# A change to a kernel

A Trainium2 kernel in raw Bass. Each change is traced through the code before it is run; then its result is given, and at the end why.

## The inputs

From the reference program:

~~~python
D_MODEL = 1024
BATCH = 1
SEQ = 1024
DEPTH = 1
PLE_DIM = 256
N_HEADS = 16
N_KV_HEADS = 2
HEAD_DIM = 64
GROUP = N_HEADS // N_KV_HEADS
ATTN_WIDTH = N_HEADS * HEAD_DIM
KV_WIDTH = N_KV_HEADS * HEAD_DIM
CONV_WIDTH = D_MODEL
CONV_KERNEL = 31
WINDOW = 128
BLOCK = 128
ROPE_DIM = HEAD_DIM // 4
ROPE_THETA = 500000.0
N_BRANCH = 2
EPS = 1e-6
MAX_POS_OFFSET = 1024
COL_SIZES = (CONV_WIDTH, CONV_WIDTH, CONV_WIDTH,
             ATTN_WIDTH, KV_WIDTH, KV_WIDTH, ATTN_WIDTH,
             D_MODEL, D_MODEL)
IN_WIDTH = sum(COL_SIZES)
kernel_name = "hybrid_conformer_conv_swa_sink_gated_merge"
_drawn_inputs = setup_inputs
def setup_inputs(seed: int = 0) -> dict:
    key = jax.random.key(seed)
    ks = jax.random.split(key, 20)
    f32 = jnp.float32
    x = jax.random.normal(ks[0], (BATCH, SEQ, D_MODEL), f32)
    p = jax.random.normal(ks[1], (DEPTH, BATCH, SEQ, PLE_DIM), f32)
    offsets = jax.random.randint(ks[2], (BATCH, 1), 0, MAX_POS_OFFSET, dtype=jnp.int32)
    positions = offsets + jnp.arange(SEQ, dtype=jnp.int32)[None, :]
    w_in = jax.random.normal(ks[3], (DEPTH, D_MODEL, IN_WIDTH), f32) * D_MODEL ** -0.5
    ln_pre = 1.0 + 0.05 * jax.random.normal(ks[4], (DEPTH, D_MODEL), f32)
    ln_post = 1.0 + 0.05 * jax.random.normal(ks[5], (DEPTH, D_MODEL), f32)
    w_dw = jax.random.normal(ks[6], (DEPTH, CONV_KERNEL, CONV_WIDTH), f32) * CONV_KERNEL ** -0.5
    b_dw = 0.02 * jax.random.normal(ks[7], (DEPTH, CONV_WIDTH), f32)
    conv_ln_g = 1.0 + 0.05 * jax.random.normal(ks[8], (DEPTH, CONV_WIDTH), f32)
    conv_ln_b = 0.02 * jax.random.normal(ks[9], (DEPTH, CONV_WIDTH), f32)
    w_pw = jax.random.normal(ks[10], (DEPTH, CONV_WIDTH, CONV_WIDTH), f32) * CONV_WIDTH ** -0.5
    sinks = 0.5 * jax.random.normal(ks[11], (DEPTH, N_HEADS), f32)
    w_br_conv = jax.random.normal(ks[12], (DEPTH, CONV_WIDTH, D_MODEL), f32) * CONV_WIDTH ** -0.5
    w_br_attn = jax.random.normal(ks[13], (DEPTH, ATTN_WIDTH, D_MODEL), f32) * ATTN_WIDTH ** -0.5
    w_out = jax.random.normal(ks[14], (DEPTH, D_MODEL, D_MODEL), f32) * D_MODEL ** -0.5
    w_ple_gate = jax.random.normal(ks[15], (DEPTH, D_MODEL, D_MODEL), f32) * D_MODEL ** -0.5
    w_ple_proj = jax.random.normal(ks[16], (DEPTH, PLE_DIM, D_MODEL), f32) * PLE_DIM ** -0.5
    return {"x": x, "p": p, "positions": positions, "w_in": w_in, "ln_pre": ln_pre,
            "ln_post": ln_post, "w_dw": w_dw, "b_dw": b_dw, "conv_ln_g": conv_ln_g,
            "conv_ln_b": conv_ln_b, "w_pw": w_pw, "sinks": sinks, "w_br_conv": w_br_conv,
            "w_br_attn": w_br_attn, "w_out": w_out, "w_ple_gate": w_ple_gate,
            "w_ple_proj": w_ple_proj}
def setup_inputs(seed=0):
    import zlib
    import numpy as np
    out = dict(_drawn_inputs(seed))
    spreads = {}
    factors = {'conv_ln_b': 4.323, 'sinks': 8.0}
    for name, (base, spread) in spreads.items():
        noise = np.random.default_rng([zlib.crc32(name.encode()), seed]).standard_normal(out[name].shape)
        drawn = base * np.exp(spread * noise) if base else spread * noise
        out[name] = __import__('jax').numpy.asarray(drawn.astype(out[name].dtype))
    for name, factor in factors.items():
        out[name] = (out[name] * factor).astype(out[name].dtype)
    return out
~~~

## The kernel

This version passes the check below. Parts that the changes do not touch are left out, as marked.

~~~python
from contextlib import ExitStack
import concourse.bass as bass
from concourse import mybir
F32 = mybir.dt.float32
F32R = mybir.dt.float32r
I32 = mybir.dt.int32
U32 = mybir.dt.uint32
ALU = mybir.AluOpType
ACT = mybir.ActivationFunctionType
AX_X = mybir.AxisListType.X
P = 128
D = 1024
S = 1024
KT = D // P
HALF = 512
PLE_KT = 2
TAPS = 31
# ... lines 18 to 32 left out
K_TILE, V_TILE = 4, 5
# ... lines 34 to 41 left out
PAIRS = KT // 2
KP = KT // 2
P1, P2, P6, Q5, P7, Q3, P4 = range(7)
GLU, VAL, GCONV, GATTN = range(4)
EARLY = [(GLU, 1), (VAL, 1), (GCONV, 0), (GCONV, 1), (GLU, 2), (VAL, 2), (GCONV, 2), (GCONV, 3), (GLU, 3), (VAL, 3)]
EARLY += [(GATTN, i) for i in range(PAIRS)]
ORDER = (P1, Q5, P6, P2, P7, Q3, P4)
PLACE = {n: idx for idx, n in enumerate(ORDER)}
EARLY_PRODUCTS = 7 * len(EARLY)
EARLY_LAST = EARLY_PRODUCTS - 7
VALUES = {s: c for c, s in enumerate(s for s, (kind, _) in enumerate(EARLY) if kind == VAL)}
# ... lines 53 to 59 stand in the diff
SEQ += [(G, i, n) for i in range(2) for n in range(P6, P4 + 1)]
SEQ += [(G, i, n) for i in range(2, PAIRS) for n in range(7)]
AT = {product: b for b, product in enumerate(SEQ)}
PRODUCTS = len(SEQ)
LAST_PAIR = PRODUCTS - 7
KEEPS = {product: c for c, product in enumerate(x for x in SEQ if x[2] in (P1, P6, Q5, P7))}
HIGHS = {part: c for c, part in enumerate((
    ("a11", 0), ("a11", 1), ("a11", 2), ("a22", 0), ("a12", 0), ("s2", 0), ("a11", 3), ("s1", 0), ("s3", 0), ("s4", 0),
    ("a12", 3), ("s2", 3), ("s1", 3), ("s3", 3), ("a22", 3), ("s4", 3)))}
LOWS = {part: c for c, part in enumerate((
    ("a11", 0), ("a11", 1), ("a11", 2), ("a22", 0), ("a12", 0), ("s2", 0), ("a11", 3), ("s1", 0), ("a12", 3), ("s2", 3),
    ("s1", 3), ("s3", 0), ("s3", 3), ("s4", 0), ("a22", 3), ("s4", 3)))}
SUMS = {part: c for c, part in enumerate((
# ... lines 73 to 78 left out
COL = {name: 8 * j for j, name in enumerate(("ln_pre", "ln_post", "ln_g", "ln_b", "b_dw"))}
COL_TAPS = 40
COL_INV = COL_TAPS + KT * TAPS
COL_SGN = COL_INV + 1
NCOL = COL_SGN + 1
def build(nc, dram):
    with ExitStack() as ctx:
        def sem(name):
            return ctx.enter_context(nc.semaphore(name))
        KB = 1024
        start = (nc.sbuf_base + 31) // 32 * 32
        RA, RB, RC, RD, RE = (start + 32 * KB * j for j in range(5))
        W = start + 160 * KB
        GB = W + 24 * KB
        def at(name, shape, dt, offset):
            return nc.alloc_sbuf_tensor_at(name, [P] + shape, dt, offset=offset)
# ... lines 95 to 128 left out
        block_raw = at("block_raw", [7, HALF], F32, GB + 24 * KB - 192)
        early_raw = at("early_raw", [7, HALF], F32, GB + 24 * KB - 192)
        early_rest = at("early_rest", [HALF], F32, GB + 14 * KB)
        v_last = at("v_last", [P], F32, GB + 24 * KB - 192)
# ... lines 133 to 148 left out
        w_second = at("w_second", [KT * P], F32, GB + 24 * KB - 192)
        tanh_t = at("tanh_t", [S], F32, GB)
        diag_hi = at("diag_hi", [NB, P], F32R, GB)
        diag_lo = at("diag_lo", [NB, P], F32R, GB + 4 * KB)
        var_hi = at("var_hi", [S], F32R, GB + 4 * KB)
        post_hi = at("post_hi", [HALF], F32R, GB)
        x_ring = at("x_ring", [4, HALF], F32, GB + 4 * KB)
        ring = at("ring", [2, S], F32, GB + 4 * KB)
# ... lines 157 to 162 stand in the diff
        sums = at("sums", [S], F32, GB + 16 * KB)
        sums_lo = at("sums_lo", [S], F32R, GB + 16 * KB)
        sums_hi = at("sums_hi", [S], F32R, RE + 16 * KB)
        ident = at("ident", [P], F32, GB + 20 * KB)
        ones = at("ones", [P], F32R, GB + 20 * KB + 512)
        mixed = at("mixed", [P], F32, GB + 21 * KB)
        upper_q = at("upper_q", [P], F32, GB + 21 * KB + 512)
# ... lines 170 to 181 stand in the diff
        small += 8 * NB
        assert small <= GB + 24 * KB - 192 and GB + 38 * KB - 192 <= nc.sbuf_usable_end
        psg = ctx.enter_context(nc.psum_tensor("psg", [P, 2, S], F32))
        psb = ctx.enter_context(nc.psum_tensor("psb", [P, 4, HALF], F32))
        consts_loaded = sem("consts_loaded")
        ident_loaded = sem("ident_loaded")
        masks_loaded = sem("masks_loaded")
# ... lines 189 to 201 left out
        ps_free = [sem("ps_free0"), sem("ps_free1")]
# ... lines 203 to 206 left out
        vec = sem("vec")
# ... lines 208 to 229 left out
        conv_done = sem("conv_done")
# ... lines 231 to 269 left out
        early_made = sem("early_made")
        early_kept = sem("early_kept")
        early_read = sem("early_read")
        early_tanh = sem("early_tanh")
# ... lines 274 to 276 left out
        u_made = sem("u_made")
# ... lines 278 to 296 left out
        end_tanh = sem("end_tanh")
        stored = sem("stored")
        XT, XR, PT, WALL, WPAIR, COLS, CONST, POS, SINKS, OUT = (dram[n] for n in (
# ... lines 300 to 307 stand in the diff
        QUARTER = HALF // 2
        LAST_P = 2 * NB - 1
        def gate_bank(p):
# ... lines 311 to 323 left out
        def col(name, k):
            return cols[:, k + COL[name]:k + COL[name] + 1]
        class Chain:
            def __init__(self, eng, s):
                self.eng, self.s, self.base, self.n = eng, s, 0, 0
            def step(self, ins):
                ins.then_inc(self.s, 1)
                self.n += 1
            def wait(self):
                self.eng.wait_ge(self.s, self.base + self.n)
            def enter(self, i, per, first=0):
                self.before, self.per = self.base + self.n, per
                self.base, self.n = (i - first) * per + self.before, 0
# ... lines 337 to 393 left out
        def from_slot(eng, b):
            if b < 6:
                eng.wait_ge(tile_done, H0 - 1 + KT + (b >= 3))
            else:
                eng.wait_ge(product_made, slot_before(b) + 1)
# ... lines 399 to 407 left out
        def from_early_slot(eng, b):
            if b < 6:
                eng.wait_ge(tile_done, K_TILE - 1 + KT + (b >= 3))
            else:
                eng.wait_ge(early_made, early_slot_before(b) + 1)
# ... lines 413 to 419 left out
        def from_memory(eng, s):
            eng.wait_ge(early_loaded[s % 2], (16, 32)[s % 2] * (s // 2 + 1))
        def early_source(s, n):
            return early_block(s, {P1: 0, P2: 2, Q5: 0, P6: 0, P7: 1, Q3: 3, P4: 2}[n])
        def early_bank(s, n):
            return psg_banks[:, {P2: 1, Q5: 2, Q3: 2}.get(n, 3 * (s % 2)), :]
        def early_quarter(n):
            return ((0, upper), (1, lower), (1, upper), (0, lower))[n]
# ... lines 428 to 434 stand in the diff
            else:
                eng.wait_ge(early_tanh, 4 * TANHS[s] + 4)
        def ring_free(eng, s, row):
            if s - 1 in VALUES:
                eng.wait_ge(u_made, 4 * VALUES[s - 1] + 4)
            elif s - 1 in SPILLS:
                eng.wait_ge(spilled[row], 16 * SPILLS[s - 1] + 16)
# ... lines 442 to 446 left out
        def _(sp):
# ... lines 448 to 459 left out
            for c in range(NB):
                if c == 2:
                    sp.dma_start(wp_raw[:, 1, :], WALL[:, 1, :]).then_inc(wp_loaded[1], 16)
                if c == 4:
                    sp.dma_start(ident[:], CONST[:, 0, :]).then_inc(ident_loaded, 16)
# ... lines 465 to 467 left out
            sp.dma_start(cols[:], COLS).then_inc(consts_loaded, 16)
            for k in range(KT):
                sp.dma_start(conv[:, k, :], XT[:, k, :]).then_inc(x_loaded[k], 16)
# ... lines 471 to 477 stand in the diff
                if s >= 2:
                    sp.wait_ge(early_split_lo, 7 * (s - 1))
                if s % 2 == 0:
# ... lines 481 to 486 left out
            def pack(j):
                n, c = pack_of(j)
                sp.wait_ge(ps_free[j % 2], (Q0 + j) // 2 + 5)
# ... lines 490 to 499 left out
            sp.wait_ge(early_made, EARLY_LAST)
            load_tile(K_TILE)
# ... lines 502 to 506 left out
            sp.wait_ge(early_made, EARLY_PRODUCTS)
            load_tile(Q0 + 1)
            sp.wait_ge(ps_free[0], K_TILE // 2 + 5)
# ... lines 510 to 524 left out
                    sp.dma_start(kdup[half * HD:half * HD + ROT, g, :], packs[0][ROT * g:ROT * g + ROT, :]).then_inc(k_dup, 16)
            sp.wait_ge(unpacked[0], 96)
            sp.wait_ge(k_dup, 128)
            for j in range(3, 6):
# ... lines 529 to 534 stand in the diff
            def load_block(b):
                g, i, n = SEQ[b]
                if b >= 7:
                    sp.wait_ge(pair_lo, b - 6)
                if n in (P1, P2, Q3):
                    source = WPAIR[:, {P1: 0, P2: 2, Q3: 3}[n], len(EARLY) + PAIRS * g + i, :]
                else:
                    sp.wait_ge(sums_made, 128 * (g + 1))
                    source = WSUM[:, {Q5: 0, P6: 1, P7: 2, P4: 3}[n], PAIRS * g + i, :]
                sp.dma_start(block_raw[:, b % 7, :], source).then_inc(block_loaded[b % 7], 16)
# ... lines 545 to 548 left out
            for b in range(PRODUCTS):
                load_block(b)
                if b == AT[G, 0, P4] + 3:
                    sp.wait_ge(merged_spilled[0], 16 * (KT // 2))
                    sp.wait_ge(merged_spilled[1], 16 * (KT // 2))
                    sp.wait_ge(product_made, AT[F, 3, P4] + 1)
# ... lines 555 to 585 left out
        def _(pe):
# ... lines 587 to 600 left out
            def first_pair():
# ... lines 602 to 605 left out
                for slot, k, n in order:
                    w, r = kinds[n]
                    if (k, n) == (0, 0):
                        pe.wait_ge(w_hi_ready, PLE_STEPS + 1 + slot)
                        pe.wait_ge(ps_free[slot], KT // 2)
# ... lines 611 to 622 left out
            def tile(a2, j, rhs_hi, rhs_lo, ready=None, halves=(0, 1), beside=None):
                pe.wait_ge(w_lo_ready, a2 * 2 + (j + PLE_STEPS + 1))
                pe.wait_ge(ps_free[j], a2 + 4)
# ... lines 626 to 630 left out
            def late_pair(first, rhs_hi, rhs_lo, ready, half):
# ... lines 632 to 634 left out
                for slot, k in order:
                    if k == 0:
                        pe.wait_ge(w_lo_ready, first + slot + PLE_STEPS + 1)
                        pe.wait_ge(ps_free[slot], first // 2 + 4)
# ... lines 639 to 694 left out
            for n in range(WARM_UP):
                nc.tensor.matmul(psb[:, 0, 0:P], ones[:].bitcast(F32), ones[:].bitcast(F32), start=True, stop=True)
# ... lines 697 to 711 left out
            pe.wait_ge(ps_free[0], 1)
            ple_tile(3)
            pe.wait_ge(w_lo_ready, 2)
            pe.wait_ge(ps_free[1], 1)
# ... lines 716 to 718 left out
            pe.wait_ge(ps_free[1], 2)
# ... lines 720 to 723 left out
                if n == 0:
                    broadcast((1, 2))
            pe.wait_ge(ple_free, 2)
# ... lines 727 to 733 stand in the diff
                else:
                    at_s = {P6: 0, Q5: 1, P7: 2, Q3: 3}[n]
                    a_hi, a_lo = early_hi[:, at_s, :, :], early_lo[:, at_s, :, :]
                bank = early_bank(s, n)
                pe.wait_ge(early_split_lo, b + 1)
                if s == 0 and n == P1:
                    pe.wait_ge(ps_free[0], K_TILE // 2 + 4)
                if s == 0 and n == Q5:
                    pe.wait_ge(ps_free[1], K_TILE // 2 + 4)
                if s == 0 and n in (Q5, P6, P7, Q3):
# ... lines 744 to 757 stand in the diff
                        mm = nc.tensor.matmul(bank, pair_w[:, at_w, w, k * P:(k + 1) * P], r[:, k, :],
                                              start=(not onto and k == 0 and m == 0), stop=(k == KP - 1 and m == 2),
                                              skip_group_check=onto)
                mm.then_inc(early_made, 1)
            first_pair()
            tile(1, 0, h_hi, h_lo)
            tile(1, 1, h_hi, h_lo)
# ... lines 765 to 771 stand in the diff
            main_read(pe, len(EARLY) - 1)
            tile(K_TILE // 2, 1, h_hi, h_lo)
            def turn_values(k):
                if k != 2:
                    return
                pe.wait_ge(ps_free[1], 4 + V_TILE // 2 + 1)
# ... lines 778 to 784 left out
            def scores(p, jp):
                n, g = divmod(p, 2)
                i = 2 * p + jp
                if p == 0 and jp == 0:
                    pe.wait_ge(conv_done, KT)
# ... lines 790 to 835 left out
            def half_evicted(p):
# ... lines 837 to 839 left out
                else:
                    pe.wait_ge(ps_free[n % 2], (C0 + n) // 2 + 5)
# ... lines 842 to 936 left out
            def seventh(g, i, n):
                b = AT[g, i, n]
                onto = n in (P6, P7, Q3, P4)
# ... lines 940 to 1000 left out
        def _(pool):
# ... lines 1002 to 1085 left out
            own.wait()
            nc.gpsimd.tensor_scalar(cos_t[:], cos_t[:], -2.0, 1.0, ALU.mult, ALU.add).then_inc(trig_ready, 1)
            nc.gpsimd.tensor_scalar(sin_t[:], sin_t[:], cols[:, COL_SGN:COL_SGN + 1], None, ALU.mult).then_inc(trig_ready, 1)
# ... lines 1089 to 1113 left out
        def _(act):
# ... lines 1115 to 1122 left out
            def read_out(a2, j):
                act.wait_ge(ps_free[j], a2 + 5)
            def split_high(dst, k, src, scale=1.0):
                settled()
                nc.scalar.activation(dst[:, k, :], src, ACT.Copy, scale=scale).then_inc(hi_ready, 1)
            def spill(dst, slot):
                act.dma_start(dst, ring[:, slot, :]).then_inc(spilled[slot], 16)
# ... lines 1130 to 1142 left out
            def square_rows(c):
                act.wait_ge(row_loaded[c], 16)
                nc.scalar.activation(x_rows[:, c, :], x_rows[:, c, :], ACT.Square,
                                     accum_out=sq_sums[:, c:c + 1]).then_inc(rows_squared, 1)
# ... lines 1147 to 1172 left out
            nc.scalar.activation(tanh_t[:], psg[:, 0, :], ACT.Tanh, scale=0.5).then_inc(ps_free[0], 1)
# ... lines 1174 to 1179 left out
            act.wait_ge(ps_free[1], KT // 2 + 1)
            nc.scalar.activation(tanh_t[:], psg[:, 0, :], ACT.Tanh, scale=0.5).then_inc(ps_free[0], 1)
            def early_high(b):
                s, n = b // 7, ORDER[b % 7]
                from_early_slot(act, b)
                if n in (P1, P2, Q3):
                    from_memory(act, s)
                else:
                    act.wait_ge(early_summed, 4 * s + {Q5: 1, P7: 2, P6: 3, P4: 4}[n])
                nc.scalar.activation(pair_w[:, early_slot(b), 0, :], early_source(s, n), ACT.Copy).then_inc(early_split_hi, 1)
# ... lines 1190 to 1207 stand in the diff
                nc.scalar.activation(place, source, ACT.Tanh, scale=0.5).then_inc(early_tanh, 1)
            def early_spill(s, row):
                kind, i = EARLY[s]
                act.wait_ge(early_tanh, 4 * TANHS[s] + 4)
                spill(GATES[:, i + KP * row + (2 * KT if kind == GCONV else 0), :], row)
            def early_events(s, n):
# ... lines 1214 to 1220 stand in the diff
                        early_tanh_of(s, 2)
                        early_tanh_of(s, 3)
                if n == P4 and s in SPILLS:
# ... lines 1224 to 1227 left out
            for b in range(6, EARLY_PRODUCTS):
# ... lines 1229 to 1231 left out
                if b == EARLY_LAST + 4:
                    high(K_TILE // 2 - 1, 2)
# ... lines 1234 to 1236 left out
            act.wait_ge(early_made, EARLY_PRODUCTS)
            nc.scalar.activation(w_hi[:, 1, :], w_second[:], ACT.Copy).then_inc(w_hi_ready, 1)
            product_done(K_TILE // 2, 0)
            nc.scalar.activation(k_raw[:], psg[:, 0, :], ACT.Copy).then_inc(ps_free[0], 1)
            high(K_TILE // 2, 2)
            product_done(K_TILE // 2, 1)
            nc.scalar.activation(v_t[:], psg[:, 1, :], ACT.Copy).then_inc(ps_free[1], 1)
            def query_tile(j):
                product_done((Q0 + j) // 2, j % 2)
                settled()
                nc.scalar.activation(qo[:, j, :], psg[:, j % 2, :], ACT.Copy).then_inc(ps_free[j % 2], 1)
# ... lines 1248 to 1296 left out
            def gate_half(p):
# ... lines 1298 to 1308 left out
                nc.scalar.activation(gate_val[:], gate_bank(p), ACT.Copy).then_inc((half_free, ps_free[n % 2])[h], 1)
# ... lines 1310 to 1366 left out
            def c_high(k):
                act.wait_ge(ln_full, k + 1)
                settled()
                dst, src = ((c_hi[:, 0, k, :], conv[:, k, 0:HALF]) if k < KP else
# ... lines 1371 to 1385 left out
            def keep(g, i, n):
                act.wait_ge(product_made, AT[g, i, n] + 1)
                if n == P1 and (g, i) == (G, 1):
                    dst = kept_second[:]
                else:
                    dst = {P1: kept[:, 0, :], P6: kept[:, 1, :], Q5: kept_q5[:], P7: kept[:, 0, :]}[n]
# ... lines 1392 to 1554 left out
        def _(dve):
            own = Chain(dve, vec)
            stt = nc.vector.scalar_tensor_tensor
            def product_done(a2, j):
                dve.wait_ge(tile_done, a2 * 2 + (j + KT + 1))
            def low(step, slot):
                dve.wait_ge(w_hi_ready, step + 1)
                nc.vector.tensor_tensor(w_lo[:, slot, :], w_raw[:, slot, :], w_hi[:, slot, :].bitcast(F32),
                                        ALU.subtract).then_inc(w_lo_ready, 1)
            def tile_low(t):
                low(t + PLE_STEPS, t % 2)
            def split_low(dst, hi, k, src, count, scale=1.0):
                dve.wait_ge(hi_ready, count)
                stt(dst[:, k, :], src, scale, hi[:, k, :].bitcast(F32), ALU.mult, ALU.subtract).then_inc(lo_ready, 1)
            def variance(n, c=slice(0, NB)):
                dve.wait_ge(msq_done, n - 2)
                nc.vector.tensor_scalar(mean_sq[:, c], psb[:, 2, c], 1.0 / D, EPS, ALU.mult, ALU.add).then_inc(msq_ready, 1)
            def sums_in_parts(hi, part):
                own.step(nc.vector.tensor_copy(hi, sums[:, part]))
                own.wait()
                nc.vector.tensor_tensor(sums_lo[:, part], sums[:, part], hi.bitcast(F32), ALU.subtract).then_inc(parts_ready, 1)
            def root_step(part, guess, step):
                own.step(nc.vector.tensor_tensor(step, guess, guess, ALU.mult))
                own.wait()
                own.step(stt(step, step, -0.5, sums[:, part], ALU.mult, ALU.mult))
                own.wait()
                own.step(stt(guess, step, 1.5, guess, ALU.add, ALU.mult))
                own.wait()
            def start_root(count, source, part, guess, step):
                dve.wait_ge(bcast_done, count)
                own.step(nc.vector.tensor_scalar(sums[:, part], source, 1.0 / D, EPS, ALU.mult, ALU.add))
                own.wait()
                own.step(nc.vector.tensor_scalar(guess.bitcast(I32), sums[:, part].bitcast(I32), -0.5, ROOT_SEED,
                                                 ALU.mult, ALU.add))
                own.wait()
                root_step(part, guess, step)
            def variance_of_rows(c):
                dve.wait_ge(rows_squared, c.stop)
                nc.vector.tensor_scalar(mean_sq[:, c], sq_sums[:, c], 1.0 / D, EPS, ALU.mult, ALU.add).then_inc(msq_ready, 1)
            def diagonal(n, c=slice(0, NB), hi=diag_hi, lo=diag_lo, at=0):
# ... lines 1595 to 1602 left out
                own.wait()
                own.step(nc.vector.tensor_tensor(rstd_lo[:, c], rstd[:, c], rstd_hi[:, c].bitcast(F32), ALU.subtract))
                own.wait()
# ... lines 1606 to 1609 left out
            nc.vector.tensor_tensor(wp_lo[:, 0, 0:FIRST], wp_raw[:, 0, 0:FIRST], wp_hi[:, 0, 0:FIRST].bitcast(F32),
                                    ALU.subtract).then_inc(w_first_lo, 1)
            for n, (k, part) in enumerate(P_PARTS):
                if n == 2:
                    dve.wait_ge(w_hi_ready, 1)
                    nc.vector.tensor_tensor(wp_lo[:, 0, FIRST:], wp_raw[:, 0, FIRST:], wp_hi[:, 0, FIRST:].bitcast(F32),
                                            ALU.subtract).then_inc(w_lo_ready, 1)
                dve.wait_ge(p_hi_ready, n + 1)
                nc.vector.tensor_tensor(p_lo[:, k, part], p_raw[:, k, part], p_hi[:, k, part].bitcast(F32),
                                        ALU.subtract).then_inc(p_lo_ready, 1)
# ... lines 1620 to 1627 left out
            nc.vector.tensor_tensor(wp_lo[:, 1, :], wp_raw[:, 1, :], wp_hi[:, 1, :].bitcast(F32),
                                    ALU.subtract).then_inc(w_lo_ready, 1)
# ... lines 1630 to 1641 left out
            def norm_column(k):
                dve.wait_ge(x_loaded[k], 16)
                stt(conv[:, k, :], conv[:, k, :], col("ln_pre", k), banks01, ALU.mult, ALU.mult).then_inc(full_ready, 1)
# ... lines 1645 to 1652 left out
            for k in range(2, KT):
                if k + 1 < KT:
                    norm_column(k + 1)
                low_column(k)
# ... lines 1657 to 1663 stand in the diff
                            0: (s1, s2, ALU.subtract), 3: (s4, s2, ALU.add)}[n]
                dve.wait_ge(lo_ready, KT)
                dve.wait_ge(early_s_made, made)
                nc.vector.tensor_tensor(sum_of(n), a, b, op).then_inc(early_s_made, 1)
            def early_row_low(n, made):
                dve.wait_ge(early_s_hi, made)
                nc.vector.tensor_tensor(early_lo[:, n], sum_of(n), early_hi[:, n].bitcast(F32), ALU.subtract).then_inc(early_s_ready, 1)
            def plain_input(q):
                product_done(q, 1)
                dve.wait_ge(ps_free[0], KT // 2 + q + 1)
# ... lines 1674 to 1676 left out
                stt(into, tanh_t[:], 1.0, psg[:, 1, :], ALU.add, ALU.mult).then_inc(ps_free[1], 1)
# ... lines 1678 to 1686 left out
            for made, n in enumerate((1, 2, 0, 3)):
                early_row_low(n, made + 1)
            def conv_steps():
                for q in range(KT):
# ... lines 1691 to 1720 stand in the diff
                for _ in range(n):
                    next(steps, None)
            def early_take(s, n):
                kind, i = EARLY[s]
                row, half = early_quarter(n)
                dve.wait_ge(early_made, 7 * s + PLACE[(P2, P7, Q3, P4)[n]] + 1)
                if kind == VAL:
                    place = conv[:, i + KP * row, half]
                    dve.wait_ge(early_tanh, 4 * TANHS[s - 1] + 4)
# ... lines 1730 to 1752 stand in the diff
                    if n == Q3:
# ... lines 1754 to 1765 stand in the diff
                dve.wait_ge(packed[n], loaded)
                dve.wait_ge(trig_ready, 2)
                dve.nop(nofuse=True)
                own.step(nc.vector.stream_shuffle(rotated, t, swap))
                own.wait()
                own.step(nc.vector.tensor_tensor(rotated, rotated, sin_t[0:rows, columns], ALU.mult))
                own.step(nc.vector.tensor_tensor(t, t, cos_t[0:rows, columns], ALU.mult))
                own.wait()
                nc.vector.tensor_tensor(t, t, rotated, ALU.add).then_inc(rope_done, 1)
            def rope_in_place(j, columns, before, kept=None, rotated=None):
                dve.wait_ge(ps_free[j % 2], (Q0 + j) // 2 + 5)
                t, rotated = qo[:, j, columns], rtmp[:, columns] if rotated is None else rotated
                kept = work[:, columns] if kept is None else kept
# ... lines 1779 to 1781 left out
                own.wait()
                own.step(nc.vector.stream_shuffle(rotated, t, swap))
                own.wait()
                own.step(nc.vector.tensor_tensor(rotated, rotated, sin_t[:, columns], ALU.mult))
                own.step(nc.vector.tensor_tensor(kept, t, cos_t[:, columns], ALU.mult))
# ... lines 1787 to 1795 stand in the diff
            def heads(ap, n):
                return ap.rearrange("p (a q) -> p a q", a=1).to_broadcast([P, n, P])
            def maxima(p, jp):
# ... lines 1799 to 1802 left out
                if n == 0:
                    four_scores = probs[g][:, 4 * jp:4 * jp + 4, :]
                    stt(four_scores, heads(upper_q[:], 4), NEG, score_banks(jp)[:, :, P:], ALU.mult, ALU.add).then_inc(prev_used, 1)
# ... lines 1806 to 1811 left out
            def with_sinks(p):
                g8 = slice(8 * (p % 2), 8 * (p % 2) + 8)
                own.wait()
                own.step(stt(smax[:, g8], smax[:, g8], SCALE, sinks[:, g8], ALU.mult, ALU.max))
                own.wait()
                own.step(nc.vector.tensor_scalar(nmax[:, g8], smax[:, g8], -1.0, None, ALU.mult))
                own.wait()
                nc.vector.tensor_tensor(esink[:, g8], sinks[:, g8], smax[:, g8], ALU.subtract).then_inc(max_ready, 1)
            def normalise(p):
# ... lines 1821 to 1824 left out
                own.wait()
                own.step(nc.vector.reciprocal(rden[:, g8], denom[:, g8]))
                own.wait()
# ... lines 1828 to 1842 left out
            def gate_half(p):
# ... lines 1844 to 1849 left out
                else:
                    dve.wait_ge(ps_free[n % 2], (C0 + n) // 2 + 5)
                stt(ring[:, n % 2, half], tanh_t[:, half], 1.0, gate_val[:], ALU.add, ALU.mult).then_inc(gated, 1)
            def value_steps(first, last):
# ... lines 1854 to 1856 left out
                nc.vector.tensor_tensor(vstep[upper_half, first:last, :], vmix[upper_half, first:last, :],
                                        vmix[upper_half, first + 1:last + 1, :], ALU.subtract).then_inc(vstep_ready, 1)
                nc.vector.tensor_tensor(vstep[lower_half, first:mid, :], vmix[lower_half, first + 2:mid + 2, :],
                                        vmix[lower_half, first + 1:mid + 1, :], ALU.subtract).then_inc(vstep_ready, 1)
                if last == NB - 1:
                    nc.vector.tensor_tensor(vstep[lower_half, NB - 2, :], v_last[lower_half], vmix[lower_half, NB - 1, :],
                                            ALU.subtract).then_inc(vstep_ready, 1)
            for p in range(2 * NB):
# ... lines 1865 to 1891 left out
                if p == 14:
                    dve.wait_ge(sums_hi_ready, 1)
                    nc.vector.tensor_tensor(sums_lo[:], sums[:], sums_hi[:].bitcast(F32), ALU.subtract).then_inc(sums_lo_ready, 1)
# ... lines 1895 to 1899 left out
            def centre(c):
                dve.wait_ge(mean_done, 1)
                stt(conv[:, c, :], banks01, -1.0 / D, conv[:, c, :], ALU.mult, ALU.add).then_inc(centred, 1)
# ... lines 1903 to 1941 left out
            def c_low(k):
                dve.wait_ge(hi_ready, k + (2 * KT + 1))
                blocks, row, src = ((0, k, conv[:, k, 0:HALF]) if k < KP else
# ... lines 1945 to 1972 left out
            def take(g, i, n):
                gi = PAIRS * g + i
                row, half = ((0, upper), (1, lower), (1, upper), (0, lower))[n]
# ... lines 1976 to 1982 left out
                source = quarter[:]
# ... lines 1984 to 1993 left out
                else:
                    source = product_bank(g, i, P4)
# ... lines 1996 to 2207 left out
def kernel(x, p, positions, w_in, ln_pre, ln_post, w_dw, b_dw, conv_ln_g, conv_ln_b,
# ... lines 2209 to 2232 left out
    taps = np.asarray(w_dw)[0].reshape(TAPS, KT, P).transpose(2, 1, 0).reshape(P, KT * TAPS)
# ... lines 2234 to 2236 left out
    cols = np.concatenate([per_tile(a) for a in (ln_pre, ln_post, conv_ln_g, conv_ln_b, b_dw)] +
# ... lines 2238 to 2251 left out
    dram = {n: nc.dram_tensor(n, SHAPES[n], mybir.dt.from_np(a.dtype), kind="ExternalInput").ap() for n, a in arrays.items()}
    dram["gates"] = nc.dram_tensor("gates", [P, 3 * KT, S], F32, kind="Internal").ap()
    dram["w_sums"] = nc.dram_tensor("w_sums", [P, 4, 2 * PAIRS, HALF], F32, kind="Internal").ap()
    dram["merged"] = nc.dram_tensor("merged", [P, KT, S], F32, kind="Internal").ap()
    dram["ple"] = nc.dram_tensor("ple", [P, KT, S], F32, kind="Internal").ap()
    dram["outT"] = nc.dram_tensor("outT", [P, KT, S], F32, kind="ExternalOutput").ap()
# ... lines 2258 to 2261 left out
~~~

## The check

Each version is built for the chip and then run in the instruction-level simulator with its race detector on. The run must end, and the outputs must be finite and agree with the reference within bounds. A version can fail by a data race, a semaphore race, a deadlock, NaN or inf, wrong values, a read of memory that it has not written, or a refusal by the build. The simulator fills memory that was never written with NaN and refuses most reads of bytes that still belong to an earlier tile.

## Change 1, to the kernel above

~~~diff
--- before.py
+++ after.py
@@ -53,7 +53,9 @@
 TANHS = {s: c for c, s in enumerate(s for s, (kind, _) in enumerate(EARLY) if kind != VAL)}
 SPILLS = {s: c for c, s in enumerate(s for s, (kind, _) in enumerate(EARLY) if kind in (GCONV, GATTN))}
 CONV_ROWS = (0, 4, 1, 5, 2, 6, 3, 7)
-EARLY_MEANS = {4: 0, 6: 1, 8: 2, 10: 3}
+EARLY_MEANS = {4: 0, 6: 1, 8: 2, 11: 3}
+OTHER_TAPS = {P1: 4, Q5: 4, P6: 3, P2: 4, P7: 3, Q3: 2, P4: 4}
+VAL_TAPS = {P1: 4, Q5: 3, P6: 3, P2: 3, P7: 1, Q3: 1, P4: 3}
 F, G = range(2)
 SEQ = [(F, i, n) for i in range(PAIRS) for n in range(7)]
 SEQ += [(G, 0, P1), (G, 0, P2), (G, 1, P1), (G, 1, P2)]
@@ -157,6 +159,8 @@
         work = at("work", [S], F32, GB + 12 * KB)
         square = at("square", [HALF], F32, GB + 14 * KB)
         kept = at("kept", [2, HALF], F32, GB)
+        fir_sum = at("fir_sum", [HALF], F32, GB)
+        fir_taps = at("fir_taps", [KT, 16], F32, GB + 21 * KB)
         kept_q5 = at("kept_q5", [HALF], F32, GB + 12 * KB)
         quarter = at("quarter", [HALF], F32, GB + 14 * KB)
         kept_second = at("kept_second", [HALF], F32, GB + 16 * KB)
@@ -170,12 +174,12 @@
         cols = at("cols", [NCOL], F32, GB + 22 * KB)
         small = GB + 22 * KB + 4 * ((NCOL + 7) // 8 * 8)
         names = {}
-        for name, n in (("half_g", KT), ("half_b", KT), ("mean_sq", 8), ("rstd", 8), ("expo", 8), ("sq_sums", 8), ("sinks", 16),
+        for name, n in (("half_g", KT), ("half_b", KT), ("two_b", KT), ("mean_sq", 8), ("rstd", 8), ("expo", 8), ("sq_sums", 8), ("sinks", 16),
                         ("smax", 16), ("nmax", 16), ("esink", 16), ("denom", 16), ("rden", 16)):
             names[name] = at(name, [n], F32, small)
             small += 4 * n
-        half_g, half_b, mean_sq, rstd, expo, sq_sums = (names[n] for n in (
-            "half_g", "half_b", "mean_sq", "rstd", "expo", "sq_sums"))
+        half_g, half_b, two_b, mean_sq, rstd, expo, sq_sums = (names[n] for n in (
+            "half_g", "half_b", "two_b", "mean_sq", "rstd", "expo", "sq_sums"))
         sinks, smax, nmax, esink, denom, rden = (names[n] for n in ("sinks", "smax", "nmax", "esink", "denom", "rden"))
         rstd_hi = at("rstd_hi", [NB], F32R, small)
         rstd_lo = at("rstd_lo", [NB], F32, small + 4 * NB)
@@ -300,8 +304,11 @@
             "xT", "x_rows", "pT", "weights", "w_pairs", "cols", "masks", "positions", "sinks_b", "outT"))
         GATES, PLE, MERGED, WSUM = dram["gates"], dram["ple"], dram["merged"], dram["w_sums"]
         banks01 = psb[:, 0:2, :].rearrange("p b s -> p (b s)")
-        def conv_sums(n):
-            return psb[:, 2 * n:2 * n + 2, :].rearrange("p b s -> p (b s)")
+        def fir_bank(n):
+            return psb[:, n, :]
+        def by_parity(row):
+            both = row.rearrange("p (m e) -> p m e", e=2)
+            return both[:, :, 0], both[:, :, 1]
         def score_banks(jp):
             return psb[:, 2 * jp:2 * jp + 2, :].rearrange("p b (h k) -> p (b h) k", h=2)
         psg_banks = psg[:].rearrange("p slot (b c) -> p (slot b) c", b=2)
@@ -428,7 +435,12 @@
         def kept_at(s, n):
             return 3 * s + {P1: 1, Q5: 2, P6: 3}[n]
         def early_read_by(s, n):
-            return 3 * s + n + 1
+            return 2 * s + n
+        def first_read(eng, s):
+            if s in VALUES:
+                eng.wait_ge(u_made, 4 * VALUES[s] + 1)
+            else:
+                eng.wait_ge(early_tanh, 4 * TANHS[s] + 1)
         def main_read(eng, s):
             if s in VALUES:
                 eng.wait_ge(u_made, 4 * VALUES[s] + 4)
@@ -471,7 +483,6 @@
                 spill_ple(k)
             load_weights(PLE_STEPS + 2, 0, PLE_STEPS + 1)
             load_weights(PLE_STEPS + 3, 1, PLE_STEPS + 2)
-            sp.dma_start(mixed[:], CONST[:, 1, :]).then_inc(masks_loaded, 16)
             sp.dma_start(upper_q[:], CONST[:, 2, :]).then_inc(masks_loaded, 16)
             sp.dma_start(sinks[:], SINKS).then_inc(masks_loaded, 16)
             for s in range(len(EARLY)):
@@ -529,6 +540,8 @@
                 pack(j)
                 load_tile(Q0 + 4 + j)
             unpack(1)
+            sp.wait_ge(conv_done, KT)
+            sp.dma_start(mixed[:], CONST[:, 1, :]).then_inc(masks_loaded, 16)
             with sp.Fori(C0 // 2 + 1, H0 // 2) as i:
                 for j in range(2):
                     load_weights(i * 2 + (PLE_STEPS + j), j, i * 2 + (j + 1))
@@ -727,7 +740,7 @@
             ple_tile(7)
             def early_product(s, n):
                 b = 7 * s + PLACE[n]
-                onto = n in (P6, P7, Q3, P4)
+                onto = n in (P2, P6, P7, Q3, P4)
                 if n in (P1, P2, P4):
                     rows, half = {P1: (slice(0, KP), upper), P2: (slice(KP, KT), upper), P4: (slice(KP, KT), lower)}[n]
                     a_hi, a_lo = h_hi[:, rows, half], h_lo[:, rows, half]
@@ -744,14 +757,12 @@
                     pe.wait_ge(early_s_ready, {Q5: 1, P6: 3, P7: 3, Q3: 4}[n])
                 if s >= 2 and n == P1:
                     main_read(pe, s - 2)
-                if s >= 1 and n == P2:
-                    pe.wait_ge(early_read, early_read_by(s - 1, 0))
                 if s >= 1 and n == Q5:
                     pe.wait_ge(early_read, early_read_by(s - 1, 2))
                 if n == P4:
                     pe.wait_ge(early_read, early_read_by(s, 1))
                 elif onto:
-                    pe.wait_ge(early_kept, kept_at(s, {P6: P1, P7: P6, Q3: Q5}[n]))
+                    pe.wait_ge(early_kept, kept_at(s, {P2: P1, P6: P1, P7: P6, Q3: Q5}[n]))
                 at_w = early_slot(b)
                 for k in range(KP):
                     for m, (w, r) in enumerate(((0, a_hi), (1, a_hi), (0, a_lo))):
@@ -765,7 +776,7 @@
             for s in range(len(EARLY)):
                 for n in ORDER:
                     early_product(s, n)
-            pe.wait_ge(early_read, early_read_by(len(EARLY) - 1, 0))
+            first_read(pe, len(EARLY) - 1)
             main_read(pe, len(EARLY) - 2)
             tile(K_TILE // 2, 0, h_hi, h_lo)
             pe.wait_ge(early_read, early_read_by(len(EARLY) - 1, 2))
@@ -1190,18 +1201,22 @@
             def early_keep(s, n):
                 act.wait_ge(early_made, 7 * s + PLACE[n] + 1)
                 if n == P1 and s == 0:
+                    act.wait_ge(ps_free[0], K_TILE // 2 + 4)
+                elif n == P1:
+                    first_read(act, s - 1)
+                elif n == P6 and s == 0:
                     act.wait_ge(ps_free[1], K_TILE // 2 + 4)
                 elif s > 0:
-                    act.wait_ge(early_read, early_read_by(s - 1, {P1: 0, Q5: 1, P6: 2}[n]))
-                dst = {P1: kept[:, 0, :], P6: kept[:, 1, :], Q5: kept_q5[:]}[n]
+                    act.wait_ge(early_read, early_read_by(s - 1, {Q5: 1, P6: 2}[n]))
+                dst = {P1: early_bank(s, P2), P6: kept[:, 1, :], Q5: kept_q5[:]}[n]
                 nc.scalar.activation(dst, early_bank(s, n), ACT.Copy).then_inc(early_kept, 1)
             def early_tanh_of(s, n):
                 row, half = early_quarter(n)
                 place = ring[:, row, half]
-                if n == 3:
-                    act.wait_ge(early_made, 7 * s + PLACE[P4] + 1)
+                if n in (0, 3):
+                    act.wait_ge(early_made, 7 * s + PLACE[(P2, P4)[n // 3]] + 1)
                     ring_free(act, s, row)
-                    source = early_bank(s, P4)
+                    source = early_bank(s, (P2, P4)[n // 3])
                 else:
                     act.wait_ge(early_read, early_read_by(s, n))
                     source = place
@@ -1214,7 +1229,7 @@
                 if n in (P1, Q5, P6):
                     early_keep(s, n)
                 if s in TANHS:
-                    if n == P7:
+                    if n == P2:
                         early_tanh_of(s, 0)
                     if n == P4:
                         early_tanh_of(s, 1)
@@ -1657,7 +1672,12 @@
             taps = cols[:, COL_TAPS:COL_TAPS + KT * TAPS]
             own.step(nc.vector.tensor_scalar(taps, taps, 0.5, None, ALU.mult))
             own.step(nc.vector.tensor_scalar(half_g[:], cols[:, COL["ln_g"]:COL["ln_g"] + KT], 0.5, None, ALU.mult))
+            own.step(nc.vector.tensor_scalar(two_b[:], cols[:, COL["b_dw"]:COL["b_dw"] + KT], 2.0, None, ALU.mult))
             own.step(nc.vector.tensor_scalar(half_b[:], cols[:, COL["ln_b"]:COL["ln_b"] + KT], 0.5, None, ALU.mult))
+            by_row = taps.rearrange("p (i j) -> p i j", j=TAPS)
+            own.wait()
+            own.step(nc.vector.tensor_copy(fir_taps[:, :, 0], by_row[:, :, 0]))
+            own.step(nc.vector.tensor_tensor(fir_taps[:, :, 1:], by_row[:, :, 1::2], by_row[:, :, 2::2], ALU.add))
             def early_row_sum(n, made):
                 s2, s1, s3, s4 = (sum_of(j) for j in range(4))
                 a, b, op = {1: (s3, s1, ALU.subtract), 2: (s2, s3, ALU.subtract),
@@ -1691,30 +1711,51 @@
                     i = CONV_ROWS[q]
                     def tap(shift):
                         return cols[:, COL_TAPS + i * TAPS + PAD - shift:COL_TAPS + i * TAPS + PAD - shift + 1]
+                    def both(shift):
+                        return fir_taps[:, i, 15 - shift:16 - shift]
                     out = conv[:, i, :]
                     row = sums[:] if q == 0 else out
-                    sums_of = (conv_sums(0), conv_sums(1))
+                    even, odd = by_parity(row)
+                    out_even, out_odd = by_parity(out)
+                    of_even, of_odd, of_sum = (fir_bank(n) for n in range(3))
                     if q < 2:
                         dve.wait_ge(ps_free[1], KT // 2 + q + 1)
                     else:
                         dve.wait_ge(u_made, 4 * (q // 2))
                     if q > 0:
                         dve.wait_ge(conv_done, q)
-                    own.step(nc.vector.tensor_scalar(sums_of[1][:, 1:], row[:, 0:S - 1], tap(1), col("b_dw", i), ALU.mult, ALU.add))
+                    own.wait()
+                    own.step(nc.vector.tensor_scalar(of_even[:, 1:], even[:, 0:HALF - 1], tap(2), col("b_dw", i), ALU.mult, ALU.add))
                     yield
-                    own.step(nc.vector.tensor_scalar(sums_of[0][:, 2:], row[:, 0:S - 2], tap(2), None, ALU.mult))
+                    own.step(nc.vector.tensor_scalar(of_odd, odd, tap(1), None, ALU.mult))
                     yield
-                    for shift in range(3, TAPS):
-                        dst = sums_of[shift % 2][:, shift:]
-                        dve.wait_ge(vec, own.base + own.n - 1)
-                        own.step(stt(dst, row[:, 0:S - shift], tap(shift), dst, ALU.mult, ALU.add))
-                        yield
-                    own.wait()
-                    own.step(nc.vector.tensor_scalar(out[:, 0:1], row[:, 0:1], tap(0), col("b_dw", i), ALU.mult, ALU.add))
-                    own.step(stt(out[:, 1:], row[:, 1:], tap(0), sums_of[1][:, 1:], ALU.mult, ALU.add))
+                    if q == 0:
+                        dve.wait_ge(ps_free[1], KT // 2 + 2)
+                    own.step(nc.vector.tensor_tensor(fir_sum[:], even, odd, ALU.add))
                     yield
                     own.wait()
-                    nc.vector.tensor_tensor(out[:, 2:], out[:, 2:], sums_of[0][:, 2:], ALU.add).then_inc(conv_done, 1)
+                    own.step(nc.vector.tensor_scalar(of_sum, fir_sum[:], both(0), two_b[:, i:i + 1], ALU.mult, ALU.add))
+                    yield
+                    for k in range(1, 16):
+                        chains = [(of_even, even, k + 1, tap(2 * k + 2))] if k < 15 else []
+                        chains += [(of_odd, odd, k, tap(2 * k + 1))] if k < 15 else []
+                        chains += [(of_sum, fir_sum[:], k, both(k))]
+                        for acc, source, shift, weight in chains:
+                            dve.wait_ge(vec, own.base + own.n - 2)
+                            own.step(stt(acc[:, shift:], source[:, 0:HALF - shift], weight, acc[:, shift:], ALU.mult, ALU.add))
+                            yield
+                    own.wait()
+                    own.step(nc.vector.tensor_scalar(out_even[:, 0:1], even[:, 0:1], tap(0), col("b_dw", i), ALU.mult, ALU.add))
+                    own.step(stt(out_even[:, 1:], even[:, 1:], tap(0), of_even[:, 1:], ALU.mult, ALU.add))
+                    yield
+                    own.wait()
+                    own.step(nc.vector.tensor_tensor(out_odd, of_sum, out_even, ALU.subtract))
+                    yield
+                    own.wait()
+                    own.step(nc.vector.tensor_tensor(out_even[:, 1:], out_even[:, 1:], of_odd[:, 0:HALF - 1], ALU.add))
+                    yield
+                    own.wait()
+                    nc.vector.tensor_tensor(out_odd, out_odd, of_odd, ALU.subtract).then_inc(conv_done, 1)
                     yield
             steps = conv_steps()
             def taps(n):
@@ -1730,23 +1771,23 @@
                 else:
                     place = ring[:, row, half]
                     ring_free(dve, s, row)
-                if n < 3:
-                    dve.wait_ge(early_kept, kept_at(s, (P1, Q5, P6)[n]))
-                    a, b, op = ((early_bank(s, P2), kept[:, 0, :], ALU.add), (kept_q5[:], early_bank(s, P7), ALU.subtract),
-                                (early_bank(s, Q3), kept[:, 1, :], ALU.subtract))[n]
-                    nc.vector.tensor_tensor(place, a, b, op).then_inc(early_read, 1)
+                if n in (1, 2):
+                    dve.wait_ge(early_kept, kept_at(s, (None, Q5, P6)[n]))
+                    a, b = ((kept_q5[:], early_bank(s, P7)), (early_bank(s, Q3), kept[:, 1, :]))[n - 1]
+                    nc.vector.tensor_tensor(place, a, b, ALU.subtract).then_inc(early_read, 1)
                     source = place
                 else:
-                    source = early_bank(s, P4)
+                    source = early_bank(s, (P2, P4)[n // 3])
                 if kind == VAL:
-                    if n < 3:
+                    if n in (1, 2):
                         dve.wait_ge(early_read, early_read_by(s, n))
                     stt(place, ring[:, row, half], 1.0, source, ALU.add, ALU.mult).then_inc(u_made, 1)
             taps(2)
             plain_input(1)
+            taps(2)
             for s, (kind, i) in enumerate(EARLY):
                 for n in ORDER:
-                    if n == P2:
+                    if n == P2 and kind == VAL:
                         early_take(s, 0)
                     if n == P7:
                         early_take(s, 1)
@@ -1754,12 +1795,7 @@
                         early_take(s, 2)
                     if n == P4 and kind == VAL:
                         early_take(s, 3)
-                    if n == P2:
-                        taps(1 if kind == VAL else 2)
-                    elif n == Q3:
-                        taps(0 if kind == VAL else 1 + s % 2)
-                    else:
-                        taps(2)
+                    taps((VAL_TAPS if kind == VAL else OTHER_TAPS)[n])
             swap = [p ^ 8 for p in range(32)]
             def rope(n, rows, columns, loaded):
                 t, rotated = packs[n][0:rows, columns], rtmp[0:rows, columns]
@@ -1787,9 +1823,9 @@
                 own.wait()
                 own.step(nc.vector.tensor_tensor(t[0:ROT], kept[0:ROT], rotated[0:ROT], ALU.add))
                 nc.vector.tensor_tensor(t[HD:HD + ROT], kept[HD:HD + ROT], rotated[HD:HD + ROT], ALU.add).then_inc(last_roped, 1)
-            taps(48)
+            taps(80)
             rope(0, P, slice(0, S), 128)
-            taps(TAPS * KT)
+            taps(52 * KT)
             rope(1, 96, slice(0, S), 96)
             rope_in_place(KT - 2, slice(0, S), 0)
             dve.wait_ge(masks_loaded, 48)
~~~

### Trace

1. Hunks in order.
 - `EARLY_MEANS` key 10 becomes 11; tables `OTHER_TAPS` and `VAL_TAPS` are new.
 - `fir_sum` at GB (2 KB) and `fir_taps` at GB+21 KB (8x16 fp32, 512 B).
 - `two_b` joins the small area, 32 B.
 - `conv_sums` becomes `fir_bank` and `by_parity`.
 - `early_read_by` becomes `2s+n`; `first_read` is new.
 - The `mixed` load moves behind `conv_done >= KT`.
 - PE: P2 becomes `onto`; its waits change.
 - ACT: P1 is kept into P2's bank; tanh 0 reads PSUM directly.
 - DVE: convolution rewritten by parity, `early_take` changed, tap counts changed.

2. Space. `fir_taps` covers GB+21 KB to GB+21 KB+512, exactly the bytes of `mixed`; `upper_q` starts at GB+21 KB+512, so there is no overlap. The small area: NCOL = 40+248+2 = 290, padded to 296, so `small` starts at GB+22 KB+1184 B. Names: three of 8, then 5 of 8 in all (mean_sq, rstd, expo, sq_sums included): half_g, half_b, two_b, mean_sq, rstd, expo, sq_sums = 7x32 = 224; six of 16 = 384. That gives 1792. Then `small += 8*NB` with NB = 8 adds 64: 1856. The limit is 2048-192 = 1856. The assert is `<=`, so it holds exactly, if no other growth stands between; the hunk prints that area whole up to the left-out-free `small += 8 * NB`.

3. `mixed` against `fir_taps`. The load waits `conv_done >= KT` = 8, and the last `both` read precedes the last `conv_done` increment on DVE by `own.wait()` steps. Does anything wait on `masks_loaded` by a partial value? `dve.wait_ge(masks_loaded, 48)` is the total of three. Other users, for instance a PE or DVE use of `mixed`, are in left-out lines. Deadlock question: SP sits at `conv_done >= 8` after `unpack(1)`, and following loads are the Fori weights. DVE before finishing the taps: `taps(80)`, `rope(0)`, `taps(52*KT)`. `rope(0)` needs `packed[0]`, issued earlier. Does the rope by DVE precede `unpack`? `unpack(1)` presumably waits on `rope_done`, and rope(1) comes after `taps(52*KT)` without needing SP beyond the packs. So the SP wait adds no cycle on printed lines.

4. Generator yields per q. Two for the first pair, one fir_sum, one of_sum: 4. The k loop: 14x3+1 = 43. Then out_even, out_odd, out_even+odd, final: 4. Total 51. `52*KT` = 416 exceeds 408, so the generator is exhausted.

5. Arithmetic. Let e[m]=x[2m], o[m]=x[2m+1]. Output even y[2m] = sum over j of w[2j]e[m-j] + w[2j+1]o[m-1-j]; y[2m+1] = sum w[2j]o[m-j] + w[2j+1]e[m-j]. of_even holds b + sum over j>=1 of w[2j]e[m-j]: tap(2) with shift 1, then k=1 gives shift 2 tap(4), and k=14 gives shift 15 tap(30). of_odd: tap(1) shift 0, k gives tap(2k+1), k=14 gives tap(29). of_sum: (e+o) with weight w[2j]+w[2j+1] at shift j, 0..15, with 2b. `both(shift)` is `fir_taps[i, 15-shift]`. tap(s) is column PAD-s with PAD = 30 (TAPS-1, since tap(30) must be column 0). fir_taps[0] = column 0 = tap(30), so both(15) = w30; fir_taps[j] = columns 2j-1 and 2j = tap(31-2j)+tap(30-2j); j=15 gives tap(1)+tap(0) = both(0); correct. `by_row[:, :, 1::2]` counts 15 columns and 2::2 counts 15; matches 1:.
 Then A = w-even*e + b = out_even; of_sum - A = w_e*o + w_o*e + w_o*o + b; subtracting of_odd (w_o*o) leaves y odd. out_even[1:] += of_odd[0:511]. All correct. of_even[:,0] is never written, but only `1:` is read, and stt at shift 2 touches only `2:`.

6. In-place hazards. With q>0, out is row. out_even[0:1] and [1:] overwrite even, after all chains by `own.wait()`. out_odd overwrites odd; of_sum and fir_sum no longer read odd. `fir_sum` read by chain. Good. For q=0 row is `sums`, out is `conv`.
 Chain spacing: the wait is `own.n-2`. With three chains per k, the previous write to the same accumulator is three steps back; the wait for n-2 completions covers it. First k=1: steps so far of_even(n=1), of_odd(2), fir_sum(3), own.wait, of_sum(4). k=1 of_even waits for 2: its predecessor is 1. of_odd: n=5, waits 3, covers 2. of_sum: n=6, waits 4, covers 4. At k=15 of_sum only: predecessor is of_sum of k=14, immediately previous; n-2 does not cover it. Order at k=14: of_even, of_odd, of_sum; then k=15: of_sum. With n steps issued, of_sum k=14 is step n itself; the wait is for n-2. So is the k=15 stt reading `of_sum[15:]` unordered with the k=14 write?

7. Check of that edge. The counter `vec` also counts other own.steps interleaved (none inside `early_take`, which increments `early_read` or `u_made`). `own.base + own.n - 2` with n = total steps leaves steps n-1 and n possibly unfinished. `if k < 15 else []` empties both side chains at k=15, so the consecutive steps are stt(of_sum, k=14) and stt(of_sum, k=15), with `acc[:, 14:]` written and `acc[:, 15:]` read and written. Between them is only a `yield`. Could an intervening DVE instruction with its own wait close it? After the yield, code such as `early_take` or nothing intervenes, in `taps(52*KT)` nothing does: the generator is drained straight through. For the q's drained there, the two are back to back. The Trainium skill's VectorE page says the pipeline drain does not make a same-engine read-after-write safe; this pair needs a wait or an explicit drain. The old code waited `own.n - 1` for two alternating chains, consistent with that requirement.

8. At what q does the drain run back to back? Taps before `taps(80)`: 4 + per s, OTHER sum 25 or VAL sum 18. With 14 EARLY entries, 3 VAL: 11x25+54 = 329, +4 = 333; +80 = 413 exceeds 408. So all are consumed by `taps(80)`, with 75 steps left, reaching back to step 333: q=6 ends at 357. Both q=6's k=15 (in q at step 47, global 353) and q=7's fall in `taps(80)`, consecutive. Even in q=0 groups of up to four steps place the pair adjacent often. The race is therefore certain to be present in issue order.

9. PSUM banks 0-2 of psb: `fir_bank(2)` is bank 2; the old code used all four, so ownership shrinks. All three are DVE only here; stt of_sum reads one PSUM tensor and one SBUF tensor, legal. `out_odd = of_sum - out_even` likewise has one PSUM input.

10. Early pipeline. P1's copy goes to P2's bank (1) before P2, which accumulates without start. Bits: bank 1 was set by an earlier matmul on that bank (the psg[0] upper half by tile work), and no `start` intervenes for P2, so accumulation lands. ACT waits `first_read(s-1)` for the drain, PE waits `early_kept` for P1. `early_read_by(s,n)` with n in {1,2}: increments two per s, so 2s+1 and 2s+2; consistent. `fir_sum` at GB shares `kept[:,0]`, which P1 no longer uses, and `tanh_t`; the first write waits `ps_free[1] >= KT//2+2`, raised by plain_input(1), the last shown tanh_t reader. No deadlock there: `taps(2)` precedes plain_input(1), the fir_sum comes after.

11. Weighing. The values, space and bank hand-offs hold on printed lines. The k=15 step reads and rewrites `of_sum` with its k=14 write only covered to n-2, and the neighbours are on one engine with no other wait. The race detector is expected to report two unordered accesses to psb bank 2 on the first q. Forecast: data race.

Verdict before the run: it fails with a data race (chance of passing: 6 in 100).

### Result

The version failed with a data race.

~~~text
RaceCondition: Single-core race (core 0)
READ(psb) without proper synchronization with prior op WRITE(psb) which is DVE instruction #112, but this READ is only synchronized with DVE instructions through #110.
Prior Instruction I-8773 : DVE TensorScalarPtr wait:S[vec]>=53 out=[dt.float32@psb_set+1038:[[2048, 128], [1, 498]]] in=[dt.float32@fir_sum_118_set:[[512, 128], [1, 498]], dt.float32@fir_taps_119_set+1:[[128, 128], [1, 1]], dt.float32@psb_set+1038:[[2048, 128], [1, 498]]] op0=AluOpType.mult reverse0=False op1=AluOpType.add reverse1=False apply_transpose=False is_tensor_scalar_addr=False is_scalar_tensor_tensor=True is_tensor_tensor_scan=False negate_second_output=False  update:S[vec]++1
Current Instruction I-8775 : DVE TensorScalarPtr wait:S[vec]>=54 out=[dt.float32@psb_set+1039:[[2048, 128], [1, 497]]] in=[dt.float32@fir_sum_118_set:[[512, 128], [1, 497]], dt.float32@fir_taps_119_set:[[128, 128], [1, 1]], dt.float32@psb_set+1039:[[2048, 128], [1, 497]]] op0=AluOpType.mult reverse0=False op1=AluOpType.add reverse1=False apply_transpose=False is_tensor_scalar_addr=False is_scalar_tensor_tensor=True is_tensor_tensor_scan=False negate_second_output=False  update:S[vec]++1
~~~

## Trying a fix

Steps 6 and 7 found this fault. I-8773 is the k=14 `of_sum` write, wait 53, step 56 of `vec`; I-8775 is k=15, wait 54. Its predecessor is DVE instruction #112, covered only through #110. The lone chain needs `own.n` in full.

~~~diff
--- before.py
+++ after.py
@@ -1742,5 +1742,5 @@
                         chains += [(of_sum, fir_sum[:], k, both(k))]
                         for acc, source, shift, weight in chains:
-                            dve.wait_ge(vec, own.base + own.n - 2)
+                            dve.wait_ge(vec, own.base + own.n - (2 if k < 15 else 0))
                             own.step(stt(acc[:, shift:], source[:, 0:HALF - shift], weight, acc[:, shift:], ALU.mult, ALU.add))
                             yield
~~~

At k=15 the wait now reaches 56 and covers the k=14 write; for k below 15 each predecessor stays three steps back, which `own.n - 2` covers. No increment, yield or byte moves, and the count that the k=15 wait now asks for comes only from DVE instructions issued before it, so no new deadlock is added. The remaining risk is a second fault hidden behind this one, in the bank 1 hand-off, the move of `mixed`, or left-out users of GB. The printed counts for those agree, so a pass is likely. Chance of passing: 84 in 100.

The patched version passed the check.

The pass confirms that the k=15 wait was the fault and that the check finds no second one behind it; the patched version was not run on a chip. The patch cures the fault and orders no more than needed: the k=14 `of_sum` write is step n itself. The other steps of the loop keep a distance of at least three, and the tail has `own.wait()`. The try's "three steps back" is one short for two steps: at k=1 the predecessors of `of_even` and `of_odd` are four steps back, which `own.n - 2` also covers.

## Why change 1 failed

The rule comes from the code and the message: a DVE instruction that reads what an earlier one wrote must be ordered behind that write by a wait or an explicit drain, here by a wait for a count of `vec` that covers it. Before the change two chains alternated by `shift % 2` up to the last tap, and `own.n - 1` always covered the write two steps back.

For a chip, the Trainium skill's VectorE page says that the pipeline drain does not make a same-engine read-after-write safe, and reports stale reads of the tail of a tile that the previous instruction wrote. The k=15 step reads all but the first column of what the k=14 step writes, not the tail alone. Neither version was run on a chip, so what a chip would return here was not measured.

The trace in hindsight. The forecast was right, by the right cause. Steps 6 and 7 decided it.

Step 8 is false in its counts. "OTHER sum 25": 4+4+3+4+3+2+4 = 24. "11x25+54 = 329, +4 = 333": 264+54+4 = 322. "+80 = 413 exceeds 408": 402, so six steps remain for `taps(52*KT)`. "75 steps left": 86. "q=7's fall in `taps(80)`": its pair is steps 403 and 404, in `taps(52*KT)`. The pair stays adjacent all the same. Its remark on q=0 is loose too: q=0 has one such pair, steps 46 and 47, and it falls across two groups, the end of P4 for `s` = 1 and the start of P1 for `s` = 2, with no DVE compute instruction between them.

Step 2's "then 5 of 8" should be four; its seven and 1856 hold.

Step 10 calls `plain_input(1)` "the last shown tanh_t reader", but the printed `gate_half` on DVE reads `tanh_t` later.

Step 3's `unpack` wait and step 10's written bits rested on left-out lines; the patched version kept both and passed.

To carry over. When interleaved accumulator chains on one engine wait on a fixed count of steps back, check the last trips, where some chains have ended: the distance to the same accumulator's previous write can shrink below what the wait covers.
